# Reordering and PSUM bank reassignment of the seven-product down projection in the MLP loop, with the weight-split steps and the residual save moved

A Trainium2 kernel in raw Bass, reviewed for correctness before it was run.

## The reference

~~~python
import jax
import jax.numpy as jnp
from jax import lax
import numpy as np
D_MODEL = 1024
BATCH = 1
SEQ = 1024
DEPTH = 2
N_MEM = 256
EPS = 1e-6
CHUNK = 64
CONV_W = 4
GLA_HEADS = 4
GLA_DK = 64
GLA_DV = 128
GLA_KEY = GLA_HEADS * GLA_DK
GLA_VAL = GLA_HEADS * GLA_DV
GLA_GATE_RANK = 16
GLA_GATE_NORM = 16.0
LRU_WIDTH = D_MODEL // 2
LRU_BLOCKS = 4
LRU_BLOCK = LRU_WIDTH // LRU_BLOCKS
LRU_C = 8.0
AB_IN = 2 * GLA_KEY + 2 * GLA_VAL + GLA_GATE_RANK + 2 * LRU_WIDTH
AB_MIX = GLA_VAL + LRU_WIDTH
GDN_HEADS = 8
GDN_DK = 128
GDN_DV = 128
GDN_KEY = GDN_HEADS * GDN_DK
GDN_VAL = GDN_HEADS * GDN_DV
GDN_CONV_CH = 2 * GDN_KEY + GDN_VAL
GDN_IN = GDN_CONV_CH + GDN_VAL + 2 * GDN_HEADS
XA_HEADS = 4
XA_DH = D_MODEL // XA_HEADS
D_FF = 4 * D_MODEL
N_EVEN = (DEPTH + 1) // 2
N_ODD = DEPTH // 2
kernel_name = "hybrid_gla_rglru_gdn_memxattn_block"
F32 = jnp.float32
def rms_norm(x, g):
    xf = x.astype(F32)
    y = xf * lax.rsqrt(jnp.mean(xf * xf, axis=-1, keepdims=True) + EPS)
    return (y * g.astype(F32)).astype(x.dtype)
def l2_norm(x):
    xf = x.astype(F32)
    return xf * lax.rsqrt(jnp.sum(xf * xf, axis=-1, keepdims=True) + EPS)
def causal_dwconv(x, w, b=None):
    K = w.shape[0]
    T = x.shape[1]
    xp = jnp.pad(x, ((0, 0), (K - 1, 0), (0, 0)))
    y = xp[:, 0:T] * w[0]
    for kk in range(1, K):
        y = y + xp[:, kk:kk + T] * w[kk]
    if b is not None:
        y = y + b
    return y
def gla_chunked(q, k, v, gk):
    B, T, H, dk = q.shape
    dv = v.shape[-1]
    N = T // CHUNK
    def to_chunks(t):
        return t.astype(F32).reshape(B, N, CHUNK, H, t.shape[-1]).transpose(1, 0, 3, 2, 4)
    qc_all = to_chunks(q) * (dk ** -0.5)
    kc_all = to_chunks(k)
    vc_all = to_chunks(v)
    bc_all = jnp.cumsum(to_chunks(gk), axis=-2)
    causal = jnp.tril(jnp.ones((CHUNK, CHUNK), dtype=bool))
    def step(S, inp):
        qc, kc, vc, bc = inp
        diff = bc[..., :, None, :] - bc[..., None, :, :]
        decay = jnp.exp(jnp.where(causal[:, :, None], diff, -jnp.inf))
        A = jnp.einsum('bhid,bhijd,bhjd->bhij', qc, decay, kc)
        o = jnp.einsum('bhij,bhjv->bhiv', A, vc) + jnp.einsum('bhid,bhdv->bhiv', qc * jnp.exp(bc), S)
        blast = bc[..., -1:, :]
        S = S * jnp.exp(blast[..., 0, :])[..., None] + jnp.einsum('bhjd,bhjv->bhdv', kc * jnp.exp(blast - bc), vc)
        return S, o
    S0 = jnp.zeros((B, H, dk, dv), F32)
    _, o = lax.scan(step, S0, (qc_all, kc_all, vc_all, bc_all))
    return o.transpose(1, 0, 3, 2, 4).reshape(B, T, H, dv)
def rglru(x, w_a, b_a, w_x, b_x, lam):
    B, T, W = x.shape
    xf = x.astype(F32)
    xb = xf.reshape(B, T, LRU_BLOCKS, LRU_BLOCK)
    r = jax.nn.sigmoid(jnp.einsum('btni,nij->btnj', xb, w_a.astype(F32)).reshape(B, T, W) + b_a.astype(F32))
    i_g = jax.nn.sigmoid(jnp.einsum('btni,nij->btnj', xb, w_x.astype(F32)).reshape(B, T, W) + b_x.astype(F32))
    log_a = -LRU_C * r * jax.nn.softplus(-lam.astype(F32))
    a = jnp.exp(log_a)
    u = jnp.sqrt(-jnp.expm1(2.0 * log_a)) * (i_g * xf)
    def combine(left, right):
        return (left[0] * right[0], right[0] * left[1] + right[1])
    _, h = lax.associative_scan(combine, (a, u), axis=1)
    return h
def gated_delta_chunked(q, k, v, g, beta):
    B, T, H, dk = q.shape
    dv = v.shape[-1]
    N = T // CHUNK
    def to_chunks(t):
        return t.astype(F32).reshape(B, N, CHUNK, H, t.shape[-1]).transpose(0, 3, 1, 2, 4)
    qc = to_chunks(q) * (dk ** -0.5)
    kc = to_chunks(k)
    vc = to_chunks(v)
    gcum = jnp.cumsum(g.astype(F32).reshape(B, N, CHUNK, H).transpose(0, 3, 1, 2), axis=-1)
    bt = beta.astype(F32).reshape(B, N, CHUNK, H).transpose(0, 3, 1, 2)[..., None]
    incl = jnp.tril(jnp.ones((CHUNK, CHUNK), dtype=bool))
    strict = jnp.tril(jnp.ones((CHUNK, CHUNK), dtype=bool), k=-1)
    L = jnp.exp(jnp.where(incl, gcum[..., :, None] - gcum[..., None, :], -jnp.inf))
    kb = kc * bt
    vb = vc * bt
    M = jnp.where(strict, jnp.einsum('bhnid,bhnjd->bhnij', kb, kc) * L, 0.0)
    IM = M + jnp.eye(CHUNK, dtype=F32)
    rhs = jnp.concatenate([vb, kb * jnp.exp(gcum)[..., None]], axis=-1)
    sol = lax.linalg.triangular_solve(IM, rhs, left_side=True, lower=True, unit_diagonal=True)
    u_all = sol[..., :dv]
    w_all = sol[..., dv:]
    Aqk = jnp.where(incl, jnp.einsum('bhnid,bhnjd->bhnij', qc, kc) * L, 0.0)
    def nfirst(t):
        return jnp.moveaxis(t, 2, 0)
    def step(S, inp):
        qn, kn, un, wn, an, gn = inp
        v_new = un - jnp.einsum('bhcd,bhdv->bhcv', wn, S)
        o = jnp.einsum('bhcd,bhdv->bhcv', qn * jnp.exp(gn)[..., None], S) + jnp.einsum('bhij,bhjv->bhiv', an, v_new)
        glast = gn[..., -1]
        S = S * jnp.exp(glast)[..., None, None] + jnp.einsum('bhcd,bhcv->bhdv', kn * jnp.exp(glast[..., None] - gn)[..., None], v_new)
        return S, o
    S0 = jnp.zeros((B, H, dk, dv), F32)
    _, o = lax.scan(step, S0, (nfirst(qc), nfirst(kc), nfirst(u_all), nfirst(w_all), nfirst(Aqk), nfirst(gcum)))
    return o.transpose(1, 0, 3, 2, 4).reshape(B, T, H, dv)
def gla_lru_mixer(h, w_in, gk_w2, gk_b, gla_g, conv_w, conv_b, w_a, b_a, w_x, b_x, lam, w_out):
    B, T, _ = h.shape
    proj = h @ w_in
    o1 = GLA_KEY
    o2 = o1 + GLA_KEY
    o3 = o2 + GLA_VAL
    o4 = o3 + GLA_VAL
    o5 = o4 + GLA_GATE_RANK
    o6 = o5 + LRU_WIDTH
    q, k, v, g_out, gk_lr, lru_x, lru_gate = jnp.split(proj, [o1, o2, o3, o4, o5, o6], axis=-1)
    gk = jax.nn.log_sigmoid((gk_lr @ gk_w2 + gk_b).astype(F32)) / GLA_GATE_NORM
    o = gla_chunked(q.reshape(B, T, GLA_HEADS, GLA_DK), k.reshape(B, T, GLA_HEADS, GLA_DK),
                    v.reshape(B, T, GLA_HEADS, GLA_DV), gk.reshape(B, T, GLA_HEADS, GLA_DK))
    o = rms_norm(o, gla_g) * jax.nn.silu(g_out.reshape(B, T, GLA_HEADS, GLA_DV).astype(F32))
    xr = causal_dwconv(lru_x, conv_w, conv_b)
    y = rglru(xr, w_a, b_a, w_x, b_x, lam) * jax.nn.gelu(lru_gate.astype(F32))
    mixed = jnp.concatenate([o.reshape(B, T, GLA_VAL), y], axis=-1).astype(h.dtype)
    return mixed @ w_out
def gdn_mixer(h, w_in, conv_w, a_log, dt_bias, norm_g, w_out):
    B, T, _ = h.shape
    proj = h @ w_in
    p1 = GDN_CONV_CH
    p2 = p1 + GDN_VAL
    p3 = p2 + GDN_HEADS
    qkv, z, b_logit, a_logit = jnp.split(proj, [p1, p2, p3], axis=-1)
    qkv = jax.nn.silu(causal_dwconv(qkv, conv_w))
    q, k, v = jnp.split(qkv, [GDN_KEY, 2 * GDN_KEY], axis=-1)
    q = l2_norm(q.reshape(B, T, GDN_HEADS, GDN_DK))
    k = l2_norm(k.reshape(B, T, GDN_HEADS, GDN_DK))
    beta = jax.nn.sigmoid(b_logit.astype(F32))
    g = -jnp.exp(a_log.astype(F32)) * jax.nn.softplus(a_logit.astype(F32) + dt_bias.astype(F32))
    o = gated_delta_chunked(q, k, v.reshape(B, T, GDN_HEADS, GDN_DV), g, beta)
    o = rms_norm(o, norm_g) * jax.nn.silu(z.reshape(B, T, GDN_HEADS, GDN_DV).astype(F32))
    return o.reshape(B, T, GDN_VAL).astype(h.dtype) @ w_out
def mem_cross_attn(h, mem_n, w_q, w_kv, w_o):
    B, T, _ = h.shape
    M = mem_n.shape[1]
    q = (h @ w_q).reshape(B, T, XA_HEADS, XA_DH).astype(F32)
    kv = mem_n @ w_kv
    k = kv[..., :D_MODEL].reshape(B, M, XA_HEADS, XA_DH).astype(F32)
    v = kv[..., D_MODEL:].reshape(B, M, XA_HEADS, XA_DH).astype(F32)
    s = jnp.einsum('bthd,bmhd->bhtm', q, k) * (XA_DH ** -0.5)
    p = jax.nn.softmax(s, axis=-1)
    o = jnp.einsum('bhtm,bmhd->bthd', p, v).reshape(B, T, D_MODEL).astype(h.dtype)
    return o @ w_o
def sq_relu_mlp(h, w1, w2):
    return jnp.square(jax.nn.relu(h @ w1)) @ w2
def setup_inputs(seed: int = 0) -> dict:
    key = jax.random.key(seed)
    ks = iter(jax.random.split(key, 64))
    def nrm(shape, fan_in):
        return jax.random.normal(next(ks), shape, F32) * (fan_in ** -0.5)
    def gain(shape):
        return 1.0 + 0.02 * jax.random.normal(next(ks), shape, F32)
    def small(shape):
        return 0.01 * jax.random.normal(next(ks), shape, F32)
    x = jax.random.normal(next(ks), (BATCH, SEQ, D_MODEL), F32)
    mem = jax.random.normal(next(ks), (BATCH, N_MEM, D_MODEL), F32)
    u = jax.random.uniform(next(ks), (N_EVEN, LRU_WIDTH), F32, minval=0.9, maxval=0.999)
    p = u ** (1.0 / LRU_C)
    lru_lambda = jnp.log(p) - jnp.log1p(-p)
    gdn_a_log = jnp.log(jax.random.uniform(next(ks), (N_ODD, GDN_HEADS), F32, minval=1.0, maxval=16.0))
    dt = jnp.exp(jax.random.uniform(next(ks), (N_ODD, GDN_HEADS), F32, minval=float(np.log(1e-3)), maxval=float(np.log(1e-1))))
    gdn_dt_bias = dt + jnp.log(-jnp.expm1(-dt))
    return {
        "x": x,
        "mem": mem,
        "mix_pre_g": gain((DEPTH, D_MODEL)),
        "mix_post_g": gain((DEPTH, D_MODEL)),
        "ab_w_in": nrm((N_EVEN, D_MODEL, AB_IN), D_MODEL),
        "gla_gk_w2": nrm((N_EVEN, GLA_GATE_RANK, GLA_KEY), GLA_GATE_RANK),
        "gla_gk_b": small((N_EVEN, GLA_KEY)),
        "gla_norm_g": gain((N_EVEN, GLA_DV)),
        "lru_conv_w": nrm((N_EVEN, CONV_W, LRU_WIDTH), CONV_W),
        "lru_conv_b": small((N_EVEN, LRU_WIDTH)),
        "lru_w_a": nrm((N_EVEN, LRU_BLOCKS, LRU_BLOCK, LRU_BLOCK), LRU_BLOCK),
        "lru_b_a": small((N_EVEN, LRU_WIDTH)),
        "lru_w_x": nrm((N_EVEN, LRU_BLOCKS, LRU_BLOCK, LRU_BLOCK), LRU_BLOCK),
        "lru_b_x": small((N_EVEN, LRU_WIDTH)),
        "lru_lambda": lru_lambda,
        "ab_w_out": nrm((N_EVEN, AB_MIX, D_MODEL), AB_MIX),
        "gdn_w_in": nrm((N_ODD, D_MODEL, GDN_IN), D_MODEL),
        "gdn_conv_w": nrm((N_ODD, CONV_W, GDN_CONV_CH), CONV_W),
        "gdn_a_log": gdn_a_log,
        "gdn_dt_bias": gdn_dt_bias,
        "gdn_norm_g": gain((N_ODD, GDN_DV)),
        "gdn_w_out": nrm((N_ODD, GDN_VAL, D_MODEL), GDN_VAL),
        "xa_pre_g": gain((DEPTH, D_MODEL)),
        "xa_mem_g": gain((DEPTH, D_MODEL)),
        "xa_post_g": gain((DEPTH, D_MODEL)),
        "xa_w_q": nrm((DEPTH, D_MODEL, D_MODEL), D_MODEL),
        "xa_w_kv": nrm((DEPTH, D_MODEL, 2 * D_MODEL), D_MODEL),
        "xa_w_o": nrm((DEPTH, D_MODEL, D_MODEL), D_MODEL),
        "mlp_pre_g": gain((DEPTH, D_MODEL)),
        "mlp_post_g": gain((DEPTH, D_MODEL)),
        "mlp_w1": nrm((DEPTH, D_MODEL, D_FF), D_MODEL),
        "mlp_w2": nrm((DEPTH, D_FF, D_MODEL), D_FF),
    }
def reference(x, mem, mix_pre_g, mix_post_g, ab_w_in, gla_gk_w2, gla_gk_b, gla_norm_g, lru_conv_w, lru_conv_b,
              lru_w_a, lru_b_a, lru_w_x, lru_b_x, lru_lambda, ab_w_out, gdn_w_in, gdn_conv_w, gdn_a_log, gdn_dt_bias,
              gdn_norm_g, gdn_w_out, xa_pre_g, xa_mem_g, xa_post_g, xa_w_q, xa_w_kv, xa_w_o, mlp_pre_g, mlp_post_g,
              mlp_w1, mlp_w2):
    h = x
    for i in range(DEPTH):
        j = i // 2
        hn = rms_norm(h, mix_pre_g[i])
        if i % 2 == 0:
            m = gla_lru_mixer(hn, ab_w_in[j], gla_gk_w2[j], gla_gk_b[j], gla_norm_g[j], lru_conv_w[j], lru_conv_b[j],
                              lru_w_a[j], lru_b_a[j], lru_w_x[j], lru_b_x[j], lru_lambda[j], ab_w_out[j])
        else:
            m = gdn_mixer(hn, gdn_w_in[j], gdn_conv_w[j], gdn_a_log[j], gdn_dt_bias[j], gdn_norm_g[j], gdn_w_out[j])
        h = h + rms_norm(m, mix_post_g[i])
        c = mem_cross_attn(rms_norm(h, xa_pre_g[i]), rms_norm(mem, xa_mem_g[i]), xa_w_q[i], xa_w_kv[i], xa_w_o[i])
        h = h + rms_norm(c, xa_post_g[i])
        f = sq_relu_mlp(rms_norm(h, mlp_pre_g[i]), mlp_w1[i], mlp_w2[i])
        h = h + rms_norm(f, mlp_post_g[i])
    return h
_drawn_inputs = setup_inputs
def setup_inputs(seed=0):
    import zlib
    import numpy as np
    out = dict(_drawn_inputs(seed))
    spreads = {}
    factors = {'mix_post_g': 2.738,
     'gla_gk_b': 8.0,
     'gla_norm_g': 3.265,
     'lru_b_a': 57.791,
     'lru_b_x': 28.605,
     'gdn_norm_g': 36.046,
     'xa_pre_g': 3.311,
     'xa_post_g': 3.354,
     'mlp_pre_g': 3.314,
     'mlp_post_g': 3.964}
    for name, (base, spread) in spreads.items():
        noise = np.random.default_rng([zlib.crc32(name.encode()), seed]).standard_normal(out[name].shape)
        drawn = base * np.exp(spread * noise) if base else spread * noise
        out[name] = jnp.asarray(drawn.astype(out[name].dtype))
    for name, factor in factors.items():
        out[name] = (out[name] * factor).astype(out[name].dtype)
    return out
~~~

## The kernel before

This version passed the check below.

Parts that the change does not touch are left out, as marked.

~~~python
from contextlib import ExitStack
import concourse.bass as bass
from concourse import mybir
F32 = mybir.dt.float32
F32R = mybir.dt.float32r
U8 = mybir.dt.uint8
ALU = mybir.AluOpType
ACT = mybir.ActivationFunctionType
AX_X = mybir.AxisListType.X
ds = bass.ds
P = 128
D = 1024
SEQ = 1024
KT = D // P
HALF = 512
N_MEM = 256
CH = 128
NCH = SEQ // CH
LEVELS = 7
EPS = 1e-6
GLA_H, GLA_DK = 4, 64
LRU_T = 4
LRU_C = 8.0
GLA_GATE_NORM = 16.0
GDN_H = 8
XA_H = 4
XA_T = 2
MLP_G, MLP_T = 8, 4
PRODUCTS = ("a1 a5 a2 b1 b5 b2 a6 a3 b6 a7 b3 b7 a4 c1 c5 b4 c6 c2 c3 c7 d1 d5 c4 d6 d2 d7 d3 d4").split()
SEVEN_G = MLP_G - 2
SEVEN_U = 2 * MLP_T + len(PRODUCTS)
SEVEN_B = 14
SUM = {"1": ("A11", "B11"), "2": ("A12", "B21"), "3": ("S4", "B22"), "4": ("A22", "T4"), "5": ("S1", "T1"),
       "6": ("S2", "T2"), "7": ("S3", "T3")}
SUM_BANK = {"1": 4, "6": 4, "7": 4, "4": 4, "5": 6, "3": 6}
SUM_OUT = {"1": (0, 0), "2": (0, 0), "6": (0, 1), "3": (0, 1), "5": (1, 1), "7": (1, 1), "4": (1, 0)}
B_READY = ("B11", "B21", "T1", "T2", "B22", "T3", "T4")
VECTORS = (("mix_pre_g", 16), ("mix_post_g", 16), ("xa_pre_g", 16), ("xa_mem_g", 16), ("xa_post_g", 16),
           ("mlp_pre_g", 16), ("mlp_post_g", 16), ("lru_conv_w", 16), ("lru_conv_b", 4), ("lru_b_a", 4),
           ("lru_b_x", 4), ("lru_lambda", 4), ("gla_gk_b", 2), ("gla_norm_g", 1), ("gdn_conv_w", 96),
           ("gdn_norm_g", 1), ("gdn_dt_bias", 8), ("gdn_a_log", 8))
COL = {name: sum(k for _, k in VECTORS[:n]) for n, (name, _) in enumerate(VECTORS)}
N_COL = sum(k for _, k in VECTORS)
class Steps:
    AHEAD = 2
    def __init__(self, sem, names):
        self.sem, self.names, self.next, self.left_out = sem, names.split(), 0, 0
    def credit(self, eng):
        self.eng = eng
        eng.sem_inc(self.sem, self.AHEAD * len(self.names))
    def at(self, name, i=0):
        return (i + self.AHEAD) * len(self.names) + (self.names.index(name) + 1)
    def done(self, ins, name, i=None):
        assert self.names[self.next] == name, (self.names[self.next], name)
        self.next = (self.next + 1) % len(self.names)
        ins.then_inc(self.sem, 1 + self.left_out)
        self.left_out = 0
        if i is not None:
            self.eng.wait_ge(self.sem, self.at(name, i))
    def leave_out(self, name):
        assert self.names[self.next] == name, (self.names[self.next], name)
        self.next = (self.next + 1) % len(self.names)
        self.left_out += 1
# ... lines 64 to 83 left out
class Plan:
    def __init__(self):
        self.banks, self.need = [], []
        self.slot, self.prev, self.nth, self.after, self.lag = [], [], [], [], []
        self.at, self.by_hand, self.until = {}, set(), {}
        self.ring, self.last, self.held, self.count = 0, {}, {}, {}
    def unit(self, width=1):
        if width == 2:
            self.ring += self.ring % 2
        banks = tuple((self.ring + k) % 4 for k in range(width))
        self.ring += width
        self.need.append(max(self.last.get(b, -1) for b in banks))
        for b in banks:
            self.last[b] = len(self.banks)
        self.banks.append(banks)
        return len(self.banks) - 1
    def fixed(self, bank):
        self.need.append(self.last.get(bank, -1))
        self.last[bank] = len(self.banks)
        self.banks.append((bank,))
        return len(self.banks) - 1
    def block(self, slot, lag=1):
        n = len(self.slot)
        self.slot.append(slot)
        self.prev.append(self.held.get(slot))
        self.held[slot] = n
        self.count[slot] = self.count.get(slot, 0) + 1
        self.nth.append(self.count[slot])
        self.after.append(None)
        self.lag.append(lag)
        return n
    def splits(self, u):
        return [n for n, p in enumerate(self.prev)
                if p is not None and self.after[p] + self.lag[p] == u and n not in self.by_hand]
    def free(self, n):
        return self.until.get(n, self.after[self.prev[n]])
def schedule():
    plan = Plan()
    def here(name):
        plan.at[name] = (len(plan.slot), len(plan.banks))
    def full(name, slots, extra=0):
        here(name)
        for s in slots:
            n = plan.block(s)
            plan.after[n] = plan.unit(2)
        for _ in range(extra):
            plan.unit(2)
    def group(name, slots):
        here(name)
        blocks = [plan.block(s) for s in slots]
        for _ in range(2):
            for n in blocks:
                plan.after[n] = plan.unit()
    full("mix0a", [n % 3 for n in range(9)], extra=2 * LRU_T + 2)
    full("mix0b", [n % 3 for n in range(9, 17)])
    here("mix0g")
    for k in range(17, 21):
        n = plan.block(k % 3)
        for _ in range(2):
            plan.after[n] = plan.fixed(7)
    for layer in range(2):
        ring = (1, 2, 0, 3) if layer else (0, 1, 2, 3)
        if layer:
            group("mix1", (0, 1, 2, 3))
            full("mix1b", [n % 4 for n in range(4, 33)])
        if layer:
            here("out1")
            blocks = [plan.block(s) for s in ring]
            for k, n in enumerate(blocks):
                plan.after[n] = plan.fixed(4 + k)
            for n in blocks:
                plan.after[n] = plan.unit()
        else:
            group("out0", ring)
        plan.by_hand.update(range(len(plan.slot) - 4, len(plan.slot)))
        here(f"kv{layer}")
        for k in range(2 * KT):
            n = plan.block(ring[k % 4], lag=2)
            plan.after[n] = plan.unit()
        for name in (f"out{layer}b", f"xq{layer}", f"xq{layer}b", f"xo{layer}", f"xo{layer}b"):
            group(name, ring)
        third = None
        for g in range(MLP_G):
            if 0 < g < MLP_G - 1:
                here(f"mlp{layer}.{g}")
                ups = [plan.block(s) for s in ring]
                for k in range(2 * MLP_T):
                    plan.after[ups[k // 2]] = plan.fixed((plan.ring + k) % 4)
                here(f"mlp{layer}.{g}b")
                downs = [plan.block(ring[k]) for k in (1, 0, 2, 1)]
                if g > 1:
                    plan.until[ups[3]] = third
                for name in PRODUCTS:
                    j = "abcd".index(name[0])
                    plan.after[downs[j]] = plan.fixed((plan.ring + j % 2) % 4 if name[1] == "2" else SUM_BANK[name[1]] + j % 2)
                    if name == "c7":
                        third = plan.after[downs[j]]
                plan.by_hand.update(ups[0 if g > 1 else 1:] + downs)
            else:
                group(f"mlp{layer}.{g}", ring)
                here(f"mlp{layer}.{g}b")
                if g:
                    ups = range(plan.at[f"mlp{layer}.{g}"][0], len(plan.slot))
                    plan.until[ups[3]] = third
                    plan.by_hand.update(ups)
                blocks = [plan.block(s, lag=1 if k == 3 else 2) for k, s in enumerate(ring)]
                for _ in range(2):
                    for n in blocks:
                        for _ in range(2):
                            plan.after[n] = plan.unit()
        u1, u2 = plan.at[f"mlp{layer}.1"][1], plan.at[f"mlp{layer}.2"][1]
        assert u2 - u1 == SEVEN_U
        for k in range(SEVEN_U):
            plan.need[u1 + k] = max(plan.need[u1 + k], plan.need[u2 + k] - SEVEN_U)
    return plan
def build(nc, xT, memT, wstream, lru_w, gk_w2, pvec_in, consts_in, masks_in, outT):
    plan = schedule()
    NB = len(plan.slot)
    base = (nc.sbuf_base + 63) // 64 * 64
    with ExitStack() as ctx:
        def place(name, offset, shape, dt):
            return nc.alloc_sbuf_tensor_at(name, shape, dt, offset=base + offset)
        def sem(name):
            return ctx.enter_context(nc.semaphore(name))
        UNIT = SEQ * 4
        WORK = 130880
        hres = place("hres", 0, [P, KT, SEQ], F32)
        lin = place("lin", 0, [P, KT * SEQ], F32)
        act = place("act", 32768, [P, KT, 2, SEQ], F32R)
# ... lines 213 to 221 left out
        work = place("work", WORK, [P, 20, SEQ], F32)
        hid = place("hid", WORK + 8 * UNIT, [P, MLP_T, 2, SEQ], F32R)
        hidf = place("hidf", WORK + 8 * UNIT, [P, MLP_T, 2, SEQ], F32)
        memhl = place("memhl", WORK + 12 * UNIT, [P, 2, KT * N_MEM], F32R)
        tq = place("tq", 0, [P, 3, 2, 2, HALF], F32R)
# ... lines 227 to 234 left out
        EXT = (0, 1, 2, 0)
        ps = ctx.enter_context(nc.psum_tensor("ps", [P, 8, HALF], F32))
        hsave = nc.dram_tensor("hsave", [P, KT, SEQ], F32, kind="Internal").ap()
        qkvz = nc.dram_tensor("qkvz", [4, GDN_H, P, SEQ], F32, kind="Internal").ap()
        ident, ones, tri = consts[:, 0:P], consts[:, P:2 * P], consts[:, 2 * P:3 * P]
        one_col, eps_col = pvec[:, N_COL:N_COL + 1], pvec[:, N_COL + 1:N_COL + 2]
        DIAG, COMPACT, CAUSAL = LEVELS, LEVELS + 1, 2 * LEVELS + 1
# ... lines 242 to 257 left out
        E = [slice(e * HALF, (e + 1) * HALF) for e in range(2)]
        def uh(t, e):
            return unit(t)[:, E[e]]
        def hh(t, e):
            return hres[:, t, E[e]]
        def ph(t, hl, e):
            return act[:, t, hl, E[e]]
# ... lines 265 to 270 left out
        SQ, SSQ, RSTD = 16, 18, 19
# ... lines 272 to 293 left out
        hid_val, t_raw, t_copy, t_hi = sem("hid_val"), sem("t_raw"), sem("t_copy"), sem("t_hi")
        w_sum, x_sum, x_hi, x_split = sem("w_sum"), sem("x_sum"), sem("x_hi"), sem("x_split")
        h_saved, h_back = sem("h_saved"), sem("h_back")
        gate_ready = sem("gate_ready")
        lru_conv, lru_lam, lru_in = sem("lru_conv"), sem("lru_lam"), sem("lru_in")
# ... lines 299 to 337 left out
        HEADS = [(0, 0), (1, 0), (0, 1), (1, 1), (2, 0), (3, 0), (2, 1), (3, 1)]
        READY = {"mix0": 0, "out0": KT, "xq0": 2 * KT, "xo0": 4 * KT, "mlp0": 5 * KT, "mix1": 7 * KT, "xq1": 9 * KT,
                 "xo1": 11 * KT, "mlp1": 12 * KT}
        POST_A, POST_B, PRE_A, PRE_B = 2, 3, 4, 5
# ... lines 342 to 346 left out
        def in_lin(first, *shape):
# ... lines 348 to 351 left out
            return lin[:, first:first + n].rearrange(f"p ({' '.join(names)}) -> p {' '.join(names)}",
                                                     **dict(zip(names, shape)))
        HI0, HI_G = 2 * 2 * MLP_T + 6 * SEVEN_G, 6
        RDY0 = 2 * 2 * MLP_T + SEVEN_B * SEVEN_G
        def slot_loads(layer, n):
            n1 = plan.at[f"mlp{layer}.1"][0]
            return 16 * [plan.slot[m] for m in range(n1, n1 + 2 * MLP_T)].count(plan.slot[n])
        def quarter(buf, o, kh):
            v = buf[:].rearrange("p (o k j n) -> p o k j n", o=2, k=2, j=2)
# ... lines 361 to 387 left out
        H = [range(4 * g, 4 * g + 4) for g in range(2)]
# ... lines 389 to 412 left out
        def _(sp):
# ... lines 414 to 421 left out
            for layer in range(2):
                n1 = plan.at[f"mlp{layer}.1"][0] + MLP_T
                for n in range(n, n1):
                    if n == plan.at["out0"][0] + 3:
                        sp.wait_ge(gqd.sem, gqd.at("q", NCH - 1))
# ... lines 427 to 429 left out
                with sp.Fori(0, SEVEN_G) as g:
                    for k in range(2 * MLP_T):
                        s = plan.slot[n1 + k]
                        sp.wait_ge(unit_done, SEVEN_U * g + (plan.free(n1 + k) + 1))
                        sp.dma_start(wraw[s][:], wstream[ds(2 * MLP_T * g + (n1 + k), 1), :, :]
                                     .rearrange("b p n -> (b p) n")).then_inc(w_in[s], 16)
                n = n1 + 2 * MLP_T * SEVEN_G
                for n in range(n, n + MLP_T):
                    load(n)
                n += 1
# ... lines 440 to 445 left out
        def _(pool):
            def gla_decays(c):
# ... lines 448 to 458 left out
                gprep.done(last, "b")
            def split_lo(n):
                s = plan.slot[n]
                pool.wait_ge(w_hi, n + 1)
# ... lines 463 to 496 left out
            for c in range(NCH):
# ... lines 498 to 500 left out
                if c in (2, 4):
                    split_lo(ng + 1 + c // 2)
            for n in range(2):
                split_lo(no + n)
            for t in range(LRU_T):
                if t == 3:
                    split_lo(no + 2)
                pool.wait_ge(lru_hi, t + 1)
                nc.gpsimd.tensor_tensor(part(t, 1), unit(t), part(t, 0).bitcast(F32), ALU.subtract) \
# ... lines 510 to 514 left out
        def _(eng):
            A = nc.scalar.activation
            link = Chain(eng, act_chain)
            count = {"sq": 0, "split": 0}
            def met():
                eng.sem_inc(act_waits, 1)
            def split_hi(n, arrived=0):
                assert n == count["split"], n
                count["split"] += 1
                s = plan.slot[n]
                eng.wait_ge(w_in[s], arrived + 16 * plan.nth[n])
                A(whi[s][:], wraw[s][:], ACT.Copy).then_inc(w_hi, 1)
            def splits(u, arrived=0):
                for n in plan.splits(u):
                    if n >= count["split"]:
                        split_hi(n, arrived)
            def first_square(src, t):
# ... lines 532 to 602 left out
            def first_parts():
                for t in range(KT):
                    eng.wait_ge(x_tile_in[t], 16)
                    A(part(t, 0), tile(hres, t), ACT.Copy, scale=col("mix_pre_g", t)).then_inc(hi_ready, 1)
                    first_square(tile(hres, t), t)
            def mixer_out(layer):
                u = plan.at[f"out{layer}"][1]
# ... lines 610 to 687 left out
                ub = plan.at[f"xo{layer}b"][1]
                for k in range(4):
                    epilogue(ub + k, 4 + k, 0)
                after_groups(3 * layer + 1, ub + 4, "mlp_pre_g", KT * layer, plan.at[f"mlp{layer}.0"][1])
            def hidden(u, k, h0, g=0, per=0):
                t, e = k % 4, k // 4
                eng.wait_ge(evac, per * g + (u + k + 1))
                link(A(hidf[:, t, 1, E[e]], hidf[:, t, 1, E[e]], ACT.Square))
                A(hid[:, t, 0, E[e]], hidf[:, t, 1, E[e]], ACT.Copy).then_inc(hid_hi, 1)
            def hidden_seven(g, u, v0, h, k):
                t, e = k // 2, k % 2
                value = hidf[:, t, 1, E[e]]
                eng.wait_ge(evac, SEVEN_U * g + (u + k + 1))
                A(value, value, ACT.Square).then_inc(hid_val, 1)
                eng.wait_ge(hid_val, 8 * g + (v0 + k + 1))
                if k not in (1, 5):
                    A(hid[:, t, 0, E[e]], value, ACT.Copy).then_inc(hid_hi, 1)
            def mlp(layer):
                b = 3 * layer + 1
                h0 = HI0 * layer
                v0, t0, x0 = 8 * SEVEN_G * layer, 10 * SEVEN_G * layer, 4 * SEVEN_G * layer
                u = plan.at[f"mlp{layer}.0"][1]
                rest(b, "mlp_pre_g", KT * layer, 2, 4)
                for k in range(4):
                    hidden(u, k, h0)
                rest(b, "mlp_pre_g", KT * layer, 4)
                rest_squares(b)
                eng.dma_start(hsave, hres[:]).then_inc(h_saved, 16)
                for k in range(4, 8):
                    splits(u + k)
                    hidden(u, k, h0)
                for k in range(8, 24):
                    splits(u + k)
                n1, u = plan.at[f"mlp{layer}.1"]
                eng.wait_ge(h_saved, 16 * (layer + 1))
                def body(g):
                    def value(k):
                        hidden_seven(g, u, v0, h0 + 8, k)
                    def up_hi(n):
                        split_hi(n, slot_loads(layer, n) * g)
                    def down_hi(j):
                        n = n1 + MLP_T + j
                        assert n == count["split"], n
                        count["split"] += 1
                        s = plan.slot[n]
                        eng.wait_ge(w_sum, 4 * g + (x0 + j + 1))
                        A(whi[s][:], wraw[s][:], ACT.Copy).then_inc(w_hi, 1)
                    def sums_hi(j):
                        x = ext[EXT[j]]
                        eng.wait_ge(x_sum, 4 * g + (x0 + j + 1))
                        A(x["hi24"][:], x["raw24"][:], ACT.Copy).then_inc(x_hi, 1)
                        A(x["hi3"][:], x["raw3"][:], ACT.Copy).then_inc(x_hi, 1)
                    def first_difference(k):
                        eng.wait_ge(t_raw, 10 * g + (t0 + 5 * k + 1))
                        A(tqf[:, 1, k, 1, :], tqf[:, 0, k, 1, :], ACT.Copy).then_inc(t_copy, 1)
                        A(tq[:, 0, k, 0, :], tqf[:, 0, k, 1, :], ACT.Copy).then_inc(t_hi, 1)
                    def differences(k):
                        eng.wait_ge(t_raw, 10 * g + (t0 + 5 * k + 3))
                        A(tq[:, 1, k, 0, :], tqf[:, 1, k, 1, :], ACT.Copy).then_inc(t_hi, 1)
# ... lines 747 to 749 left out
                        A(hid[:, 2 * k, 1, E[1]], hidf[:, 2 * k, 0, E[1]], ACT.Copy).then_inc(t_hi, 1)
                    up_hi(n1 + 1)
                    value(0)
                    up_hi(n1 + 2)
                    value(1)
                    first_difference(0)
                    up_hi(n1 + 3)
                    value(2)
                    value(3)
# ... lines 759 to 772 left out
                    sums_hi(3)
                    up_hi(n1 + 8)
                link.loop(SEVEN_G, 0, body)
                count["split"] += 2 * MLP_T * (SEVEN_G - 1)
                n, u = plan.at[f"mlp{layer}.{MLP_G - 1}"]
                for k in range(8):
# ... lines 779 to 782 left out
                    if k == 0:
                        eng.dma_start(hres[:], hsave).then_inc(h_back, 16)
                for k in range(8):
                    splits(u + 8 + k)
# ... lines 787 to 804 left out
            def mixer0():
                ua, ub = plan.at["mix0a"][1], plan.at["mix0b"][1]
                R, I = (lambda t: lin[:, t * SEQ:(t + 1) * SEQ]), (lambda t: lin[:, (4 + t) * SEQ:(5 + t) * SEQ])
# ... lines 808 to 913 left out
                output(NCH - 1)
                eng.dma_start(hres[:], xT).then_inc(x_in, 16)
                output_rms(NCH - 1)
                for e in range(2):
# ... lines 918 to 922 left out
            def mixer1():
# ... lines 924 to 972 left out
                link.loop(GDN_H - 3, 0, lambda i: body(2, i))
                count["split"] += 4 * (GDN_H - 4)
                body(7)
                all_stored = 16 + 32 * GDN_H
# ... lines 977 to 1080 left out
                def slot(inverse, old, fin, prep):
                    second, third = not fin, fin and not old
                    if inverse:
                        level(*inverse, 0)
                    if second:
                        last_gate(0)
                    if old:
                        output_rms(*old)
                    if fin and not third:
                        load(3, *fin)
                    if prep:
# ... lines 1092 to 1111 left out
                    if prep:
                        norms(*prep)
                        token_decay(*prep)
                        query_squares(*prep)
                    if inverse and not (isinstance(inverse[1], int) and inverse[1] == NCH - 1):
                        loads(inverse[0], inverse[1] + 1)
                    if inverse:
# ... lines 1119 to 1146 left out
            for t in range(KT):
                eng.dma_start(hres[:, t, :], xT[:, t, :]).then_inc(x_tile_in[t], 16)
            eng.dma_start(unit(10), lru_w).then_inc(lruw_in, 16)
            eng.dma_start(small[0:16, 0:256], gk_w2).then_inc(lruw_in, 16)
# ... lines 1151 to 1168 left out
        def _(eng):
            V = nc.vector
            TT, TS, STT = V.tensor_tensor, V.tensor_scalar, V.scalar_tensor_tensor
            link = Chain(eng, dve_chain)
            count = {"sq": 0, "adds": 0, "normed": 0, "split": 0}
            def met():
                eng.sem_inc(dve_waits, 1)
            def split_lo(n, before=0):
                assert n == count["split"], n
                count["split"] += 1
                s = plan.slot[n]
                eng.wait_ge(w_hi, before + (n + 1))
                TT(wlo[s][:], wraw[s][:], whi[s][:].bitcast(F32), ALU.subtract).then_inc(w_split, 1)
            def splits(u, before=0):
                for n in plan.splits(u):
                    if n >= count["split"]:
                        split_lo(n, before)
            def add_square(e, first, src=None):
                count["sq"] += 1
# ... lines 1188 to 1197 left out
            def chain(b, e, post, k0, pre, pre_k0, before):
# ... lines 1199 to 1210 left out
                for t in range(KT):
# ... lines 1212 to 1215 left out
                    TT(hh(t, e), hh(t, e), uh(t, e), ALU.add).then_inc(h_new, 1)
                    if stage and t:
                        lo(t - 1)
                if stage:
# ... lines 1220 to 1223 left out
            def first_lo():
                link(V.memset(unit(SSQ), 0.0))
                for t in range(KT):
                    eng.wait_ge(hi_ready, t + 1)
                    STT(out=part(t, 1), in0=tile(hres, t), scalar=col("mix_pre_g", t), in1=part(t, 0).bitcast(F32),
                        op0=ALU.mult, op1=ALU.subtract).then_inc(act_ready, 1)
                    eng.wait_ge(first_sq, t + 1)
# ... lines 1231 to 1407 left out
            def mlp(layer):
# ... lines 1409 to 1447 left out
                for k in range(16):
                    splits(u + 8 + k)
                    total(u, k, first=True)
                n1, u = plan.at[f"mlp{layer}.1"]
                v0, t0, x0 = 8 * SEVEN_G * layer, 10 * SEVEN_G * layer, 4 * SEVEN_G * layer
                eng.wait_ge(h_saved, 16 * (layer + 1))
                def body(g):
                    def value(k):
                        t, e = k // 2, k % 2
                        eng.wait_ge(unit_done, SEVEN_U * g + (u + k + 1))
                        STT(out=hidf[:, t, 1, E[e]], in0=out_of(u + k), scalar=0.0, in1=uh(RSTD, e), op0=ALU.max,
                            op1=ALU.mult).then_inc(evac, 1)
                    def up_lo(n):
                        split_lo(n, 2 * MLP_T * g)
                    def sums(j):
                        n, x = n1 + MLP_T + j, ext[EXT[j]]
                        s = plan.slot[n]
                        s2, s4 = pairs_of(x["raw24"][:, 0:2 * P]), pairs_of(x["raw24"][:, 2 * P:4 * P])
                        s3, s1 = pairs_of(x["raw3"][:]), quarter(wraw[s], 1, 0)
                        if j == 3:
                            eng.wait_ge(unit_done, SEVEN_U * g + (u + 8 + PRODUCTS.index("a7") + 1))
                        eng.wait_ge(w_in[s], slot_loads(layer, n) * g + 16 * plan.nth[n])
                        k3 = link.mark(TT(s3, quarter(wraw[s], 0, 0), s1, ALU.subtract))
                        TT(s1, s1, quarter(wraw[s], 1, 1), ALU.add).then_inc(w_sum, 1)
                        link.wait(k3)
                        k2 = link.mark(TT(s2, quarter(wraw[s], 1, 1), s3, ALU.subtract))
                        link.wait(k2)
                        TT(s4, quarter(wraw[s], 0, 1), s2, ALU.subtract).then_inc(x_sum, 1)
                    def sums_lo(j):
                        x = ext[EXT[j]]
                        eng.wait_ge(x_hi, 8 * g + (2 * x0 + 2 * j + 2))
                        TT(x["lo24"][:], x["raw24"][:], x["hi24"][:].bitcast(F32), ALU.subtract).then_inc(x_split, 1)
                        TT(x["lo3"][:], x["raw3"][:], x["hi3"][:].bitcast(F32), ALU.subtract).then_inc(x_split, 1)
                    def lo(k):
                        t, e = k // 2, k % 2
                        eng.wait_ge(hid_hi, HI_G * g + (h0 + 8 + k - (k > 1) - (k > 5) + 1))
                        TT(hid[:, t, 1, E[e]], hidf[:, t, 1, E[e]], hid[:, t, 0, E[e]].bitcast(F32),
                           ALU.subtract).then_inc(hid_ready, 1)
                    def raw(k, i):
                        eng.wait_ge(t_raw, 10 * g + (t0 + 5 * k + i))
                    def difference_lo(k, i):
                        eng.wait_ge(t_hi, 8 * g + (8 * SEVEN_G * layer + 4 * k + i))
                        if i < 4:
                            out, src, hi = tq[:, i - 1, k, 1, :], tqf[:, i - 1, k, 1, :], tq[:, i - 1, k, 0, :]
                        else:
                            out, src, hi = hid[:, 2 * k, 0, E[1]], hidf[:, 2 * k, 0, E[1]], hid[:, 2 * k, 1, E[1]]
                        TT(out, src, hi.bitcast(F32), ALU.subtract).then_inc(hid_ready, 1)
                    def first_difference(k):
                        eng.wait_ge(hid_val, 8 * g + (v0 + 4 * k + 2))
                        TT(tqf[:, 0, k, 1, :], hidf[:, 2 * k, 1, E[1]], hidf[:, 2 * k, 1, E[0]],
                           ALU.subtract).then_inc(t_raw, 1)
                        lo(4 * k)
                    def partial(k):
                        eng.wait_ge(hid_val, 8 * g + (v0 + 4 * k + 3))
                        raw(k, 1)
                        TT(hidf[:, 2 * k, 0, E[1]], hidf[:, 2 * k + 1, 1, E[0]], tqf[:, 0, k, 1, :],
# ... lines 1504 to 1516 left out
                           ALU.subtract).then_inc(t_raw, 1)
                        lo(4 * k + 3)
                    def add(i):
                        name = PRODUCTS[i]
                        o, e = SUM_OUT[name[1]]
                        t = 2 * "abcd".index(name[0]) + o
                        eng.wait_ge(unit_done, SEVEN_U * g + (u + 8 + i + 1))
                        if name[1] in "237":
                            eng.wait_ge(evac, SEVEN_U * g + (u + 8 + PRODUCTS.index(name[0] + {"2": "1", "3": "6", "7": "5"}
                                                                                    [name[1]]) + 1))
                        TT(uh(t, e), uh(t, e), out_of(u + 8 + i), ALU.add).then_inc(evac, 1)
                    up_lo(n1 + 1)
                    value(0)
                    up_lo(n1 + 2)
                    value(1)
                    first_difference(0)
                    up_lo(n1 + 3)
                    value(2)
                    partial(0)
                    value(3)
                    second(0)
                    fourth(0)
                    difference_lo(0, 3)
                    difference_lo(0, 4)
                    value(4)
                    sums(0)
                    sums(1)
                    split_lo(n1 + 4, 2 * MLP_T * g)
                    value(5)
                    first_difference(1)
                    sums_lo(0)
                    split_lo(n1 + 5, 2 * MLP_T * g)
                    value(6)
                    partial(1)
                    sums_lo(1)
                    sums(2)
                    value(7)
                    second(1)
                    fourth(1)
                    difference_lo(1, 3)
                    eng.wait_ge(evac, SEVEN_U * g + (u + 8))
                    add(0)
                    add(1)
                    difference_lo(1, 4)
                    for i in range(2, 28):
                        add(i)
                        if i == 9:
                            split_lo(n1 + 6, 2 * MLP_T * g)
                        if i == 11:
                            sums_lo(2)
                        if i == 15:
                            sums(3)
                        if i == 18:
                            split_lo(n1 + 7, 2 * MLP_T * g)
                        if i == 19:
                            sums_lo(3)
                        if i == 21:
                            up_lo(n1 + 8)
                link.loop(SEVEN_G, 8, body)
                count["split"] += 2 * MLP_T * (SEVEN_G - 1)
                n, u = plan.at[f"mlp{layer}.{MLP_G - 1}"]
                h = h0 + 8 + HI_G * SEVEN_G
                for k in range(8):
                    if k < 3:
                        split_lo(n + 1 + k)
                    splits(u + k)
                    scaled(u, k)
                    if k:
                        hidden_lo(k - 1, h)
                hidden_lo(7, h)
                eng.wait_ge(evac, u + 8)
                for k in range(8):
                    splits(u + 8 + k)
                    total(u, k)
                    if k:
                        add_square(0, k == 1)
                add_square(0, False)
                b += 1
                k0 = KT * layer
                def before(t):
                    if t < 6:
# ... lines 1598 to 1622 left out
            def mixer0():
                ua = plan.at["mix0a"][1]
                R, I = (lambda t: lin[:, t * SEQ:(t + 1) * SEQ]), (lambda t: lin[:, (4 + t) * SEQ:(5 + t) * SEQ])
# ... lines 1626 to 1742 left out
                for c in range(NCH):
# ... lines 1744 to 1752 left out
                    if c:
                        normed_output(c - 1)
                count["split"] = plan.at["out0"][0] + 3
                def gated_output(e):
                    eng.wait_ge(o_n, 4 * e + 4)
# ... lines 1758 to 1770 left out
                eng.wait_ge(w_split, plan.at["out0"][0] + 3)
                split_lo(plan.at["out0"][0] + 3)
            def mixer1():
                u, u0 = plan.at["mix1"][1], plan.at["mix1b"][1]
# ... lines 1775 to 1794 left out
                def body(h, i=0):
                    u = u0 + 1 + 4 * (h - 1)
                    for k in range(4):
                        last = h == GDN_H - 1 and k >= 2
                        if k == 3:
                            if h and not last:
                                eng.wait_ge(z_used, i + (h + 1))
                                scaled(u + 3, unit(8), i)
                            continue
                        src = unit(10 if last else k % 2)
                        if last:
                            split_lo(plan.at["out1"][0])
                        if h:
                            scaled(u + k, src, i)
# ... lines 1809 to 1833 left out
                link.loop(GDN_H - 3, 9, lambda i: body(2, i))
                count["split"] += 4 * (GDN_H - 4)
                eng.wait_ge(ba_cum, 1)
                link(V.tensor_copy(small[:, 0:64], bank(6)[:, 0:64]))
# ... lines 1838 to 1909 left out
                def next_scalars(g, c):
                    fdve[g].done(scalars(g, c if isinstance(c, int) and c == NCH - 1 else c + 1), "st")
                def kept_scalars(g, c):
                    TS(gs[g]["eq"], gs[g]["sq"], EPS * P, EPS * EPS * P, ALU.mult, ALU.add)
# ... lines 1914 to 2024 left out
        def _(eng):
# ... lines 2026 to 2033 left out
            def of_mem(kt, hl, e):
                return memhl[:, hl, kt * N_MEM:(kt + 1) * N_MEM]
            def units(pairs, e, rhs=of_act, kts=KT, first=0, width=HALF, ready=None, after=None, i=0, di=0):
                for kt in range(kts):
                    if ready:
                        eng.wait_ge(*ready(kt))
                    for n, u in pairs:
                        if kt == 0:
                            eng.wait_ge(w_split, 2 * MLP_T * i + (n + 1))
                            if plan.need[u] >= 0:
                                eng.wait_ge(evac, di * i + (plan.need[u] + 1))
# ... lines 2045 to 2100 left out
            def last_half(name, b, first=0):
                n, u = plan.at[name]
                for k in range(first, 4):
                    units([(n + k, u + 4 + k)], 1, after={3: lambda: stat(b, POST_A)} if k == 0 else None)
            def first_half(name, b, after):
                n, u = plan.at[name]
                stage = READY[name.split(".")[0]]
# ... lines 2108 to 2207 left out
            def mlp(layer):
                b = 3 * layer + 1
                h0 = RDY0 * layer
                first_half(f"mlp{layer}.0", b, [None, {3: lambda: stat(b, PRE_B)}])
                def down(n, u, h, g=0, per=0, after=None):
                    for e in range(2):
                        for k in range(4):
# ... lines 2215 to 2242 left out
                def body(g):
                    for k in range(8):
                        units([(n1 + k // 2, u1 + k)], k % 2, i=g, di=SEVEN_U)
                    for i, name in enumerate(PRODUCTS):
                        j, p, u = "abcd".index(name[0]), name[1], u1 + 8 + i
                        if p == "1":
                            eng.wait_ge(w_split, 2 * MLP_T * g + (n1 + MLP_T + j + 1))
                        if p == "6":
                            eng.wait_ge(x_split, 8 * g + (8 * SEVEN_G * layer + 2 * j + 2))
# ... lines 2252 to 2373 left out
            def mixer1():
# ... lines 2375 to 2405 left out
                K, R, M, AT, Z, S, VN, KD, QG = (heads(t) for t in (1, 9, 10, 11, 13, 15, 16, 17, 18))
# ... lines 2407 to 2686 left out
def kernel(**inputs):
# ... lines 2688 to 2692 left out
    args = {k: nc.dram_tensor(f"{k}_dram", a.shape, mybir.dt.from_np(a.dtype), kind="ExternalInput").ap()
            for k, a in arrays.items()}
    outT = nc.dram_tensor("outT_dram", (P, KT, SEQ), F32, kind="ExternalOutput").ap()
# ... lines 2696 to 2700 left out
~~~

## The change

The down projection of MLP groups 1 to 6 runs as seven products per output block, accumulated in PSUM chains. The change gives the third block's main chain (c1, c6, c7, c4) its own bank in the up-projection ring, so that c1 no longer waits for a4 to leave bank 4. It also runs a4 one product earlier, so the slot of block a frees sooner for block d. The vector engine then prepares the weights of c and d earlier, and the save of the residual to DRAM is issued after the first group's last hidden tiles.

~~~diff
--- before.py
+++ after.py
@@ -25,15 +25,16 @@
 GDN_H = 8
 XA_H = 4
 XA_T = 2
 MLP_G, MLP_T = 8, 4
-PRODUCTS = ("a1 a5 a2 b1 b5 b2 a6 a3 b6 a7 b3 b7 a4 c1 c5 b4 c6 c2 c3 c7 d1 d5 c4 d6 d2 d7 d3 d4").split()
+PRODUCTS = ("a1 a5 a2 b1 b5 b2 a6 a3 b6 a7 b3 a4 b7 c1 c5 b4 c6 c2 c3 c7 d1 d5 c4 d6 d2 d7 d3 d4").split()
 SEVEN_G = MLP_G - 2
 SEVEN_U = 2 * MLP_T + len(PRODUCTS)
 SEVEN_B = 14
 SUM = {"1": ("A11", "B11"), "2": ("A12", "B21"), "3": ("S4", "B22"), "4": ("A22", "T4"), "5": ("S1", "T1"),
        "6": ("S2", "T2"), "7": ("S3", "T3")}
 SUM_BANK = {"1": 4, "6": 4, "7": 4, "4": 4, "5": 6, "3": 6}
+THIRD_SUM = 2
 SUM_OUT = {"1": (0, 0), "2": (0, 0), "6": (0, 1), "3": (0, 1), "5": (1, 1), "7": (1, 1), "4": (1, 0)}
 B_READY = ("B11", "B21", "T1", "T2", "B22", "T3", "T4")
 VECTORS = (("mix_pre_g", 16), ("mix_post_g", 16), ("xa_pre_g", 16), ("xa_mem_g", 16), ("xa_post_g", 16),
            ("mlp_pre_g", 16), ("mlp_post_g", 16), ("lru_conv_w", 16), ("lru_conv_b", 4), ("lru_b_a", 4),
@@ -174,9 +175,12 @@
                 if g > 1:
                     plan.until[ups[3]] = third
                 for name in PRODUCTS:
                     j = "abcd".index(name[0])
-                    plan.after[downs[j]] = plan.fixed((plan.ring + j % 2) % 4 if name[1] == "2" else SUM_BANK[name[1]] + j % 2)
+                    bank = SUM_BANK.get(name[1], (plan.ring + j % 2) % 4) + (j % 2 if name[1] != "2" else 0)
+                    if j == 2 and name[1] in "1674":
+                        bank = (plan.ring + THIRD_SUM) % 4
+                    plan.after[downs[j]] = plan.fixed(bank)
                     if name == "c7":
                         third = plan.after[downs[j]]
                 plan.by_hand.update(ups[0 if g > 1 else 1:] + downs)
             else:
@@ -711,12 +715,12 @@
                 for k in range(4):
                     hidden(u, k, h0)
                 rest(b, "mlp_pre_g", KT * layer, 4)
                 rest_squares(b)
-                eng.dma_start(hsave, hres[:]).then_inc(h_saved, 16)
                 for k in range(4, 8):
                     splits(u + k)
                     hidden(u, k, h0)
+                eng.dma_start(hsave, hres[:]).then_inc(h_saved, 16)
                 for k in range(8, 24):
                     splits(u + k)
                 n1, u = plan.at[f"mlp{layer}.1"]
                 eng.wait_ge(h_saved, 16 * (layer + 1))
@@ -1472,8 +1476,11 @@
                         link.wait(k3)
                         k2 = link.mark(TT(s2, quarter(wraw[s], 1, 1), s3, ALU.subtract))
                         link.wait(k2)
                         TT(s4, quarter(wraw[s], 0, 1), s2, ALU.subtract).then_inc(x_sum, 1)
+                    def down_lo(j):
+                        eng.wait_ge(x_sum, 4 * g + (x0 + j + 1))
+                        split_lo(n1 + MLP_T + j, 2 * MLP_T * g)
                     def sums_lo(j):
                         x = ext[EXT[j]]
                         eng.wait_ge(x_hi, 8 * g + (2 * x0 + 2 * j + 2))
                         TT(x["lo24"][:], x["raw24"][:], x["hi24"][:].bitcast(F32), ALU.subtract).then_inc(x_split, 1)
@@ -1540,13 +1547,13 @@
                     difference_lo(0, 4)
                     value(4)
                     sums(0)
                     sums(1)
-                    split_lo(n1 + 4, 2 * MLP_T * g)
+                    down_lo(0)
                     value(5)
                     first_difference(1)
                     sums_lo(0)
-                    split_lo(n1 + 5, 2 * MLP_T * g)
+                    down_lo(1)
                     value(6)
                     partial(1)
                     sums_lo(1)
                     sums(2)
@@ -1559,16 +1566,16 @@
                     add(1)
                     difference_lo(1, 4)
                     for i in range(2, 28):
                         add(i)
-                        if i == 9:
-                            split_lo(n1 + 6, 2 * MLP_T * g)
-                        if i == 11:
+                        if i == 5:
+                            down_lo(2)
+                        if i == 6:
                             sums_lo(2)
-                        if i == 15:
+                        if i == 14:
                             sums(3)
-                        if i == 18:
-                            split_lo(n1 + 7, 2 * MLP_T * g)
+                        if i == 16:
+                            down_lo(3)
                         if i == 19:
                             sums_lo(3)
                         if i == 21:
                             up_lo(n1 + 8)
~~~

## The check

The check is the build for the chip, then a run in the instruction-level simulator with its race detector on. The run must end, and the outputs must be finite and agree with the reference within bounds. The ways it can end:

A. it passes
B. a data race: two accesses to the same memory (SBUF, PSUM or DRAM) that nothing orders, a PSUM bank conflict among them
C. a semaphore race: a wait that different increments can meet, or an increment or clear that is not ordered with a wait and can change what the wait sees
D. deadlock or hang: instructions wait on each other for ever, whether the build finds the cycle, the simulator stops, or the run times out
E. NaN or inf turns up in an output or on the way
F. wrong values: finite, but they differ from the reference by more than the check allows
G. a read of memory that was never written or still holds another tile's data, or an access out of bounds
H. the build refuses the kernel: no space, an operand or instruction that the hardware rules do not allow, or a check of the builder such as low-precision accumulation
I. the chip stops the program with an error

## The review, before the run

**PSUM banks (least trusted place).** With r = `plan.ring`, constant over groups 1 to 6 because `fixed` does not advance it, the users per group are:
- Bank r+2: up units 2 and 6, then c1, c6, c7, c4.
- Bank r: ups 0 and 4, a2, c2. Bank r+1: ups 1 and 5, b2, d2. So c2 and the c chain do not meet.
- Bank 4: only a1, a6, a7, a4. Bank 5: the b chain, then the d chain, with b4 at i=15 and d1 at i=20.
- Banks 6 and 7 are unchanged.

Inside the c chain nothing else writes r+2 between c1 and c4, so no other start clears its written-bits.

The new expression gives the old bank for every other product. For "2" the added term is 0, as before.

**Needs across trips.** `fixed` records the bank's last user, so c1 needs up 6, and c6, c7 and c4 each need the link before.
- `need[u2+2]` is c4, at u1+8+22 = u1+30. Minus 36 that is u1-6, below the u1-2 already held from group 0, so the `max` keeps u1-2.
- `need[u2+8]` is now a4, at u1+19. Minus 36 that is u1-17, and on trip g it names a4 of the previous trip exactly. Up 3 already waits for u1-1, the previous d4, so every earlier evacuation precedes a1 anyway.
- Group 7's unit in bank r+2 picks up c4 through `last`.

The tensor engine's product body is partly hidden. The "2" products already depended on `plan.ring`, so it very probably takes banks from the plan.

**evac order.** `add(i)` runs i = 0..27 in `PRODUCTS` order, so counts still name units. The waits for "2", "3" and "7" on 1, 6 and 5 point backwards in the new order. a4 writes tile (1,0) alone, so swapping it with b7 changes no sum.

**Slot reuse.** d reuses a's slot. `after[downs[0]]` is still the last a product, a4, now i=11. The load of d waits for its `unit_done`. That covers the raw readers too: a6 waits `x_split`, hence `x_hi`, hence `x_sum`. `sums(3)` overwrites `ext[0]` behind the explicit a7 wait, and a7 stays at i=9. `third` is still c7. All affected blocks are in `by_hand`, so `splits` does not shift.

**Progress.**
- After add(5), `down_lo(2)` waits `w_hi`. That needs ACT's `down_hi(2)`, fed by `sums(2)`, issued before `value(7)`.
- `sums_lo(2)` at 6 needs `sums_hi(2)`, fed by the same `sums(2)`.
- `sums(3)` after add(14) waits for d's load, which needs a4 at i=11. a4 needs the evacuation of a7 and the T4 operand, whose last split precedes add(2).
- `down_lo(3)` at 16 precedes d1 at 20, and `sums_lo(3)` at 19 precedes d6 at 23. `up_lo(n1 + 8)` needs b4 at 15.
- Part of ACT's body is hidden, but a step there that blocked until `sums(3)` ahead of `sums_hi(2)` would have hung the earlier version as well.

**Split order and new wait.** `split_lo` still sees n1+1 through n1+8 in order. `down_lo` waits `x_sum` at 4g+x0+j+1. `sums(j)` has been issued earlier on the same engine, increments come four per trip, and ACT uses the same thresholds. Marks stay at two per `sums`, eight per trip, matching `link.loop(SEVEN_G, 8, body)`.

**Early writes.** `wlo` of c is safe because its load followed the last use of `ups[2]`. If `ext[2]` lies in slot 3, as `third` suggests, `value(7)` has already waited for the last up unit.

**hsave.** The DMA moves later on ACT, still after `rest_squares`. ACT and DVE both wait `h_saved` at 16·(layer+1) before the loop writes `tq` over `hres`. `hidden` writes only `hid`, in the work area. DVE supplies `evac` for hidden 4 to 7 before its own wait, so there is no cycle.

**Shapes, dtypes, numerics.** Operands and summation order per tile are unchanged. No read precedes its first write.

Chances: A 0.85, B 0.05, C 0.01, D 0.04, E 0.005, F 0.025, G 0.005, H 0.01, I 0.005.
Forecast: A

## The result

The version passed the check. It also gave the right result on a Trainium2 chip.

## An earlier try

An earlier version of this change failed with a data race:

~~~text
RaceCondition: Single-core race (core 0)
WRITE(wlo1_61) without proper synchronization with prior op READ(wraw1_57) which is DVE instruction #683, but this WRITE is only synchronized with DVE instructions through #682.
Prior Instruction I-5422 : DVE TensorTensor wait:S[dve_chain]>=R[DVE_tmp_5419] out=[dt.float32@xr24_0_77_set+256:[[512, 128], [1, 256]]] in=[dt.float32@wraw1_57_set+128:[[1024, 128], [256, 2], [1, 128]], dt.float32@xr24_0_77_set:[[512, 128], [1, 256]]] op=AluOpType.subtract  update:S[x_sum]++1
Current Instruction I-5434 : DVE TensorTensor wait:S[w_hi]>=R[DVE_tmp_5431] out=[dt.float32r@wlo1_61_set:[[1024, 128], [1, 1024]]] in=[dt.float32@wraw1_57_set:[[1024, 128], [1, 1024]], dt.float32@whi1_53_set:[[1024, 128], [1, 1024]]] op=AluOpType.subtract  update:S[w_split]++1
~~~

From that version to this one:

~~~diff
--- before.py
+++ after.py
@@ -1471,18 +1471,21 @@
                         if j == 3:
                             eng.wait_ge(unit_done, SEVEN_U * g + (u + 8 + PRODUCTS.index("a7") + 1))
                         eng.wait_ge(w_in[s], slot_loads(layer, n) * g + 16 * plan.nth[n])
                         k3 = link.mark(TT(s3, quarter(wraw[s], 0, 0), s1, ALU.subtract))
                         TT(s1, s1, quarter(wraw[s], 1, 1), ALU.add).then_inc(w_sum, 1)
                         link.wait(k3)
                         k2 = link.mark(TT(s2, quarter(wraw[s], 1, 1), s3, ALU.subtract))
                         link.wait(k2)
                         TT(s4, quarter(wraw[s], 0, 1), s2, ALU.subtract).then_inc(x_sum, 1)
+                    def down_lo(j):
+                        eng.wait_ge(x_sum, 4 * g + (x0 + j + 1))
+                        split_lo(n1 + MLP_T + j, 2 * MLP_T * g)
                     def sums_lo(j):
                         x = ext[EXT[j]]
                         eng.wait_ge(x_hi, 8 * g + (2 * x0 + 2 * j + 2))
                         TT(x["lo24"][:], x["raw24"][:], x["hi24"][:].bitcast(F32), ALU.subtract).then_inc(x_split, 1)
                         TT(x["lo3"][:], x["raw3"][:], x["hi3"][:].bitcast(F32), ALU.subtract).then_inc(x_split, 1)
                     def lo(k):
                         t, e = k // 2, k % 2
                         eng.wait_ge(hid_hi, HI_G * g + (h0 + 8 + k - (k > 1) - (k > 5) + 1))
                         TT(hid[:, t, 1, E[e]], hidf[:, t, 1, E[e]], hid[:, t, 0, E[e]].bitcast(F32),
@@ -1539,45 +1542,45 @@
                     partial(0)
                     value(3)
                     second(0)
                     fourth(0)
                     difference_lo(0, 3)
                     difference_lo(0, 4)
                     value(4)
                     sums(0)
                     sums(1)
-                    split_lo(n1 + 4, 2 * MLP_T * g)
+                    down_lo(0)
                     value(5)
                     first_difference(1)
                     sums_lo(0)
-                    split_lo(n1 + 5, 2 * MLP_T * g)
+                    down_lo(1)
                     value(6)
                     partial(1)
                     sums_lo(1)
                     sums(2)
                     value(7)
                     second(1)
                     fourth(1)
                     difference_lo(1, 3)
                     eng.wait_ge(evac, SEVEN_U * g + (u + 8))
                     add(0)
                     add(1)
                     difference_lo(1, 4)
                     for i in range(2, 28):
                         add(i)
                         if i == 5:
-                            split_lo(n1 + 6, 2 * MLP_T * g)
+                            down_lo(2)
                         if i == 6:
                             sums_lo(2)
                         if i == 14:
                             sums(3)
                         if i == 16:
-                            split_lo(n1 + 7, 2 * MLP_T * g)
+                            down_lo(3)
                         if i == 19:
                             sums_lo(3)
                         if i == 21:
                             up_lo(n1 + 8)
                 link.loop(SEVEN_G, 8, body)
                 count["split"] += 2 * MLP_T * (SEVEN_G - 1)
                 n, u = plan.at[f"mlp{layer}.{MLP_G - 1}"]
                 h = h0 + 8 + HI_G * SEVEN_G
                 for k in range(8):
~~~

## Which parts matter

Each of these was run through the same check:

- the change without its part at lines 29 to 29 (from `PRODUCTS = ("a1 a5 a2 b1 b5 b2 a6 a3 b6 a7 b3 b7 a4 c1 c5 b4 c6 c2 c3 `) of the kernel before: passed the check
- the change without its part at lines 715 to 715 (from `eng.dma_start(hsave, hres[:]).then_inc(h_saved, 16)`) of the kernel before: failed with a data race ("RaceCondition: Single-core race (core 0) / WRITE(hsave) without proper synchronization with prior op WRITE(hsave) that updates h_saved to 16, but this WRITE only waited on h_saved >= 0. Both are SDMA packets (numbered per (queue, engine) ring, over the whole run, in the order their producers registered them): prior is packets on HWDGE queue of Activation (qActDynamicHW) engines 0,1,2,3,4,5,6,7,8,9,10,11,12,13,14,15 (#13 on engine 0); current is packets on HWDGE queue of Activation (qActDynamicHW) engines 0,1,2,3,4,5,6,7,8,9,10,11,12,13,14,15 (#14 on engi")

## Why

**The last weight split (the earlier try decides this place).** In `sums(j)` the last subtract, `TT(s4, quarter(wraw[s], 0, 1), s2, ALU.subtract).then_inc(x_sum, 1)`, reads the raw weights. `split_lo` then writes `wlo[s]`. The race report sets a write of `wlo1_61` against a read of `wraw1_57`, so the two names cover common bytes and the split runs over its own input. The allocation lines are left out.

The report names slot 1 and `xr24_0`. `downs` takes `ring[k]` for k in (1, 0, 2, 1) and `EXT` is (0, 1, 2, 0). Slot 1 with extra buffer 0 therefore means layer 0, block 0 or block 3.
- Block 0's split comes after `sums(1)`, whose `link.wait(k2)` waits for a later vector instruction.
- Block 3 has only `add(15)` (b4) and `add(16)` (c6) between `sums(3)` and its split. Neither is in "237", so neither waits for `evac`. Their `unit_done` waits reach back at most to evacuations made before `sums(3)`.

So block 3 is the racing one. In the earlier try its split waited only for `w_hi`. That goes back through ACT to `w_sum`, which is the s1 add. `link.wait(k2)` adds s2, and s4 is next. This fits "only synchronized with DVE instructions through #682", with s4 as #683.

The version before split block 3 after `add(18)`, which was c3. That add waits for the evacuation of c6, made by `add(16)` after `sums(3)` at i == 15. The order was a by-product, and moving the split to i == 16 lost it.

`down_lo` states the order directly: `eng.wait_ge(x_sum, 4 * g + (x0 + j + 1))`. For j = 3 the threshold is 4g+x0+4, which only the fourth s4 of trip g can reach. By the code, blocks 0, 1 and 2 were already ordered: by `sums(1)`, by the `hid_val` wait in `first_difference(1)`, and by `eng.wait_ge(evac, SEVEN_U * g + (u + 8))`. The version before used the plain split for blocks 0 and 1 at these places and passed; plain splits for blocks 0 to 2 beside `down_lo(3)` were not run.

**The new bank.** With r = `plan.ring`, c1, c6, c7 and c4 sit in bank r+2. Their only companions there are ups 2 and 6. Products a2 and c2 take bank r; b2 and d2 take r+1. Setting `THIRD_SUM` to 0 would put c2 (i = 17) in the chain's bank between c6 (16) and c7 (19) and would spoil the partial sum (not run).

On the next trip, up 2 keeps `need` u1-2. On trip g that is the previous trip's i = 26, later than c4 at 22. The accumulate flags are in lines left out, and no run isolates this part.

**Product order.** `add(i)` follows `PRODUCTS`, so `evac` counts still name units. The run with the old order and the rest of the change passed, so an earlier a4 is not needed for correctness.

**The residual save.** ACT and DVE both wait for `h_saved` at 16·(layer+1) before the loop writes `tq`, placed at offset 0 over `hres`. The `hidden` steps now in front of the save write only `hid`, elsewhere.

The run without the part at line 715 does not show that the move is needed. The report has two writes of `hsave`, packets #13 and #14 on engine 0, the second having waited for "h_saved >= 0". That fits the old line kept beside the new one. Layers 0 and 1 would be separated by the `h_saved` wait and by the `h_back` load on the same queue. The version before, with one save at the old place, passed. The old place together with the rest of this change was not run.

## On a chip

This version also gave the right result on a Trainium2 chip, so the simulator's pass did not stand alone. One chip run does not show that every timing is safe: the VectorE page of the Trainium skill measures stale reads between dependent vector instructions with no semaphore, but measures no write after read like the earlier try's. Nothing shown says what that try would have done on a chip.

## The review in hindsight

The forecast was right. The step that held was the count of the new wait: "`down_lo` waits `x_sum` at 4g+x0+j+1", with `sums(j)` issued earlier on the same engine and four increments per trip.

Two arguments were thinner than the conclusion. "Early writes" treats `wlo` as a buffer whose only hazard is its old use, and never asks what the new wait protects. The real hazard was s4's read of `wraw` against the split of block d. The visible sign was that only `add(15)` and `add(16)` now stand between `sums(3)` and the split, neither with an `evac` wait. That `wlo` and `wraw` share bytes is in lines left out.

The remark that a blocking ACT step "would have hung the earlier version as well" covers only a step waiting for `sums(3)`. `sums_lo(2)` moved from i == 11 to i == 6, so a hang on an ACT step waiting for an add between those two would have been new. The ACT lines there are left out, and the passing run closed that doubt.

## What to carry to other kernels

When a step is moved earlier on the same engine, look for waits in the steps it jumps over: one of them may have been the only thing ordering it against an earlier instruction. A semaphore from the middle of a sequence does not by itself cover the sequence's last read, so check that an in-place overwrite is ordered after every read of those bytes, the last reader's own completion included. When a moved line is tested by leaving out one half of the move, check whether the line then runs twice before concluding that the move was needed.
